# A change to a kernel

A Trainium2 kernel in raw Bass. Each change is traced through the code before it is run; then its result is given, and at the end why.

## The inputs

From the reference program:

~~~python
D_MODEL = 1024
BATCH = 1
SEQ = 128
DEPTH = 2
DEC_BATCH = 1
DEC_SEQ = 256
PAST_LEN = 128
GRID_W = 64
CHUNK = 128
Q_BLOCK = 128
SGU_GROUPS = 4
SGU_WIDTH = 256
MLA_HEADS = 4
MLA_Q_LORA = 256
MLA_KV_LORA = 128
MLA_NOPE = 64
MLA_ROPE = 32
MLA_V = 64
NA_HEADS = 4
NA_HEAD_DIM = 64
NA_WIN_ROWS = 8
NA_WIN_COLS = 16
DIFF_HEADS = 4
DIFF_QK_DIM = 64
DIFF_V_DIM = 2 * DIFF_QK_DIM
N_BRANCHES = 4
PEER_HEADS = 8
PEER_N_KEYS = 128
PEER_N_EXPERTS = PEER_N_KEYS * PEER_N_KEYS
PEER_KEY_DIM = 256
PEER_TOPK = 16
PEER_TOKEN_BLOCK = 128
ROPE_THETA = 10000.0
LN_EPS = 1e-6
NEG_BIG = -1e30
DEEPNORM_ALPHA = (2 * DEPTH) ** 0.25
DEEPNORM_BETA = (8 * DEPTH) ** -0.25
SPLITS = (SGU_WIDTH, SGU_WIDTH,
          MLA_Q_LORA, MLA_KV_LORA, MLA_ROPE,
          NA_HEADS * NA_HEAD_DIM, NA_HEADS * NA_HEAD_DIM, NA_HEADS * NA_HEAD_DIM,
          DIFF_HEADS * 2 * DIFF_QK_DIM, DIFF_HEADS * 2 * DIFF_QK_DIM, DIFF_HEADS * DIFF_V_DIM)
IN_WIDTH = sum(SPLITS)
~~~

The reference program's inputs, by name, type and shape:

~~~text
x_prompt: float32 [1, 128, 1024]
x_sample: float32 [1, 256, 1024]
cache_mla_ckv: float32 [1, 2, 128, 128]
cache_mla_krope: float32 [1, 2, 128, 32]
cache_na_k: float32 [1, 2, 128, 4, 64]
cache_na_v: float32 [1, 2, 128, 4, 64]
cache_diff_k: float32 [1, 2, 128, 4, 128]
cache_diff_v: float32 [1, 2, 128, 4, 128]
c: float32 [1, 1024]
c_ctx: float32 [1024]
w_mod: float32 [2, 1024, 6144]
b_mod: float32 [2, 6144]
w_in: float32 [2, 1024, 3232]
sgu_norm_g: float32 [2, 256]
sgu_w: float32 [2, 4, 128, 128]
sgu_b: float32 [2, 4, 128]
mla_q_norm_g: float32 [2, 256]
mla_w_uq: float32 [2, 256, 384]
mla_kv_norm_g: float32 [2, 128]
mla_w_ukv: float32 [2, 128, 512]
na_rpb: float32 [2, 4, 15, 31]
diff_lambda_q1: float32 [2, 64]
diff_lambda_k1: float32 [2, 64]
diff_lambda_q2: float32 [2, 64]
diff_lambda_k2: float32 [2, 64]
diff_norm_g: float32 [2, 128]
w_branch_a: float32 [2, 256, 1024]
w_branch_b: float32 [2, 256, 1024]
w_branch_c: float32 [2, 256, 1024]
w_branch_d: float32 [2, 512, 1024]
w_gate: float32 [2, 1024, 4096]
b_gate: float32 [2, 4096]
w_out: float32 [2, 1024, 1024]
ln1_g: float32 [2, 1024]
ln1_b: float32 [2, 1024]
peer_w_q: float32 [2, 1024, 2048]
peer_subkeys: float32 [2, 8, 2, 128, 128]
peer_u: float32 [2, 16384, 1024]
peer_v: float32 [2, 16384, 1024]
ln2_g: float32 [2, 1024]
ln2_b: float32 [2, 1024]
~~~

## The kernel

This version passes the check below. Parts that the changes do not touch are left out, as marked.

~~~python
from contextlib import ExitStack
import math
import numpy as np
import concourse.bass as bass
from concourse import mybir
F32 = mybir.dt.float32
I32 = mybir.dt.int32
U32 = mybir.dt.uint32
ALU = mybir.AluOpType
ACT = mybir.ActivationFunctionType
AX = mybir.AxisListType
P = 128
D = 1024
KD = D // P
DEPTH = 2
NT = 3
GRID_W = 64
EPS = 1e-6
ALPHA = (2 * DEPTH) ** 0.25
HEADS = 4
NOPE, ROPE, MV = 64, 32, 64
MQK = NOPE + ROPE
NA_D = 64
DQK, DV = 64, 128
PH, TOPK, NKEYS = 8, 16, 128
NEXP = NKEYS * NKEYS
KSEL = PH * TOPK
NEG_BIG = -1e30
LOWEST = -3.0e38
IN_W = 3232
AU, AV, CQ, CKV, KR, NQ, NK, NV, DQ, DK, DVO = 0, 256, 512, 768, 896, 928, 1184, 1440, 1696, 2208, 2720
C_CKV, C_KR, C_NK, C_NV, C_DK, C_DV, C_W = 0, 128, 160, 416, 672, 1184, 1696
OUT_A, OUT_B, OUT_C, OUT_D = 0, 256, 512, 768
# ... lines 34 to 36 left out
W_SLOT = 4 * 512
W_RING = 3
TT_FIRST = [0, 3, 7, 11]
B_NQ, B_NK, B_DQ, B_DK, TT_BLOCKS = 3, 5, 7, 11, 15
TT_SRC = [[CQ, CQ + 128, CKV], [NQ, NQ + 128, NK, NK + 128],
          [DQ + 128 * i for i in range(4)], [DK + 128 * i for i in range(4)]]
TT_CACHE = {0: [(2, C_CKV)], 1: [(2, C_NK), (3, C_NK + 128)], 3: [(i, C_DK + 128 * i) for i in range(4)]}
BRANCH_K = [2, 2, 2, 4]
HEAD_LAG = 2
P_BUFS = 6
S_UQ, S_UKV, S_SW, S_W = 0, 768, 1280, 1792
STAGES = [(0, (0,)), (0, (1, 2)), (1, (0,)), (1, (1, 2))]
LATENT, CONTEXT = (1, 3), (0, 2)
EXPERT_TILES = [(0, 0), (0, 1), (0, 2), (1, 0), (1, 1), (1, 2)]
TILE_NO = {lt: n for n, lt in enumerate(EXPERT_TILES)}
PAIR = 2
STEPS = KSEL // PAIR
ALL_STEPS = STEPS * len(EXPERT_TILES)
ALL_EXPERTS = PAIR * ALL_STEPS
LAG_GELU, LAG_WTS, LAG_DIAG, LAG_SUM = 1, 2, 3, 4
V_LAG = 6
SMALL = 8
TIGHT = (0, 3)
U_SMALL, V_SMALL, U_MORE, V_MORE = 4, 7, 5, 3
RINGS = U_SMALL + V_SMALL
MORE_AT = 15232
SHARE = [2, 4, 4, 2, 4, 4]
def by_vector(e):
    k, every = e % KSEL, SHARE[e // KSEL]
    return k >= 2 * LAG_SUM and k % every == every - 1
# ... lines 67 to 70 left out
def sums_before(e, vector):
    return sum(by_vector(i) == vector for i in range(e))
def row_slots(small, more, first_small, first_more):
    slot, use, before, last = [], [], [], {}
    for e in range(ALL_EXPERTS):
        n, k = e // KSEL, e % KSEL
        names = [first_small + i for i in range(small)] + ([first_more + i for i in range(more)] if n not in TIGHT else [])
        s = names[k % len(names)]
        slot.append(s)
        use.append(1 + sum(1 for x in slot[:-1] if x == s))
        before.append(last.get(s))
        last[s] = e
    return slot, use, before
U_SLOT, U_USE, U_BEFORE = row_slots(U_SMALL, U_MORE, 0, RINGS)
V_SLOT, V_USE, V_BEFORE = row_slots(V_SMALL, V_MORE, U_SMALL, RINGS + U_MORE)
M_BANKS = 6
HEAD_GROUPS = 2
HG = PH // HEAD_GROUPS
TOPK_PIECES = 15
BEST_PIECE = 11
def spread(ap, axis, n):
    shape = list(ap.shape)
    shape[axis] = n
    return ap.broadcast_to(shape)
def heads_of(m):
    return [(i, kind, h) for kind in "BCD" for i in range(len(STAGES[m][1])) for h in range(HEADS)]
def head_step(m, w):
    heads = heads_of(m)
    scores = [("s", m, w, n) for n in range(2 if heads[w][1] == "D" else 1)] if w < len(heads) else []
    pt = [("pt", m, w - HEAD_LAG)] if 0 <= w - HEAD_LAG < len(heads) else []
    o = [("o", m, w - HEAD_LAG - 1)] if w > HEAD_LAG else []
    return scores, pt + o
# ... lines 103 to 115 left out
def gates_first(m):
    return [("gate", m, 0, n) for n in range(4)]
def middle_order(m):
    heads = heads_of(m)
    per = len(heads) // 3
    for w in range(len(heads) + HEAD_LAG + 1):
        p = min(w // per, 2)
        i = w - p * per
        scores, rest = head_step(m, w)
        if i == 0:
# ... lines 126 to 129 left out
            for n, x in enumerate(late):
                share[wait + n * (steps - wait) // len(late)].append(x)
        yield from scores
        yield from share[i]
        yield from rest
def mod_stage(l):
    return CONTEXT[l]
def modt(l, j):
    return ("modt", mod_stage(l), j, l)
def mod_by_vector(l, j):
    return 4 <= j < (12 if l == 0 else 10)
def mod_items(l, parts):
    out, parts = [], list(parts)
    for n, j in enumerate(parts):
        if mod_by_vector(l, j):
            out += [("macc", mod_stage(l), j, k, l) for k in range(2)] + [modt(l, j)]
        else:
            out += [("mod", mod_stage(l), j, l)] + ([modt(l, parts[n - 1])] if n else [])
    return out if mod_by_vector(l, parts[-1]) else out + [modt(l, parts[-1])]
def stage_items(m):
    l, tiles = STAGES[m]
    T = len(tiles)
    blocks = T + (m in LATENT)
    out = [("begin", m)]
    if m in CONTEXT:
        out += mod_items(l, range(4))
    out += [("hT", m, i, q) for i in range(T) for q in range(2)]
    for j in range(7):
        out += [("proj", m, j, i) for i in range(T)]
        if m in CONTEXT and j < 6:
            out += mod_items(l, [4 + j])
    out += [("norms", m)] + gates_first(m)
    out += [("sgu", m, i) for i in range(T)]
    out += [("tt", m, i, g) for i in range(blocks) for g in range(4) if i < T or g in TT_CACHE]
    out += [("mq", m, i) for i in range(T)]
    out += [("kv", m, b) for b in range(blocks)]
    out += [("mqt", m, i) for i in range(T)]
    out += [("mkt", m, b) for b in range(blocks)]
    out += list(middle_order(m)) + [("outs", m)] + branch_items(m, 3)
    out += [("mix", m, j, i) for j in range(2) for i in range(T)]
    for i in range(T):
        out += [("ln1", m, i)] + [("h2T", m, i, q) for q in range(2)]
    out += [("h2", m, i, q) for i in range(T) for q in range(2)]
    for c in range(16):
        out.append(("pq", m, c))
        if m in CONTEXT and c == 3:
            out += mod_items(l, [10]) + mod_items(l, [11])
    out += [("ps", m, i, q) for i in range(T) for q in range(4)]
    out += [("topk", m, i, g, n) for i in range(T) for g in range(HEAD_GROUPS) for n in range(TOPK_PIECES)]
    return out
WORK = [x for m in range(len(STAGES)) for x in stage_items(m)]
PLACE = {x: n for n, x in enumerate(WORK)}
def cost(x):
    T = len(STAGES[x[1]][1])
    return {"mod": 7, "modt": 1, "macc": 6, "hT": 1, "proj": 7, "norms": 12 * T, "gate": 1.8 * T, "sgu": 1, "tt": 1,
            "mq": 2, "kv": 1, "mqt": 1, "mkt": 1, "s": 1.5, "pt": 1, "o": 1, "ot": 1, "br": 0.6 * T, "outs": 8, "gb": 1.5,
            "mix": 7, "ln1": 9, "h2T": 2, "h2": 1, "pq": 1.8 * T, "ps": 1, "topk": 2.5}.get(x[0], 0)
def deal(first, last, steps):
    total = sum(cost(x) for x in WORK[first:last])
    out, done, n = [], 0.0, first
    for i in range(len(steps)):
        while n < last and done < total * (i + 1) / len(steps):
            done += cost(WORK[n])
            n += 1
        out.append(n)
    return out
def schedule():
    at = [0] * (ALL_STEPS + LAG_SUM)
    begin = [PLACE[("begin", m)] for m in range(4)] + [len(WORK)]
    spare = 12
    for m in CONTEXT:
        lo = STEPS * TILE_NO[(STAGES[m][0], 0)]
        start = LAG_SUM if m else 0
        body = range(lo + start, lo + STEPS)
        first = begin[m + 1] if m else PLACE[("topk", m, 0, 1, 2)]
        for n in range(lo, lo + start):
            at[n] = begin[m + 1]
        for n, place in zip(body, deal(first, PLACE[("topk", m + 1, 0, 0, 0)], body)):
            at[n] = place
        first, last = PLACE[("topk", m + 1, 0, 1, 2)], begin[min(m + 3, 4)]
        body = range(lo + STEPS, lo + 3 * STEPS - spare if m == 0 else lo + STEPS + 20)
        for n, place in zip(body, deal(first, last, body)):
            at[n] = place
        for n in range(body.stop, lo + 3 * STEPS + LAG_SUM):
            at[n] = last
    assert at == sorted(at)
    return at
def finish_items(n):
    return [("fsum", n)] + [("fg", n, q) for q in range(2)] + [("fin", n)] + [("fl", n, q) for q in range(4)]
def program():
    at, g, out = schedule(), 0, []
    for place in range(len(WORK) + 1):
        while g < len(at) and at[g] <= place:
            out.append(("step", g))
            if g >= STEPS and g % STEPS == LAG_SUM - 1:
                out += finish_items(g // STEPS - 1)
            g += 1
        out += WORK[place:place + 1]
    return out
PROGRAM = program()
EXPERT_WORK = ("step", "fsum", "fg", "fin", "fl")
FIXED_BY = {"proj": "a", "gate": "a", "sgu": "v", "mq": "v", "kv": "a", "mqt": "v", "mkt": "a", "pt": "a", "ot": "a",
# ... lines 232 to 246 left out
NO_PSUM = ("begin", "macc", "norms", "outs", "ln1_rows", "ln1", "topk", "step", "fsum", "fin")
ITEMS = [x for x in PROGRAM if x[0] not in NO_PSUM]
INDEX = {x: n for n, x in enumerate(ITEMS)}
EVAC_BY = [evacuator(x) for x in ITEMS]
EVAC_COUNT = []
# ... lines 252 to 255 left out
ROWS = [x[1:] for x in WORK if x[0] == "s"]
ROW_NO = {x: n for n, x in enumerate(ROWS)}
LOCAL = {x: n - ROW_NO[(x[0], 0, 0)] for n, x in enumerate(ROWS)}
D_HEADS = [x for x in ROWS if heads_of(x[0])[x[1]][1] == "D" and x[2] == 0]
C_HEADS = [x for x in ROWS if heads_of(x[0])[x[1]][1] == "C" and x[0] in LATENT]
SLOTS = []
for _x in WORK:
# ... lines 263 to 267 left out
    elif _x[0] == "proj" and _x[3] == 0:
        SLOTS += [("in", _m, _x[2], k) for k in range(2)]
    elif _x[0] == "sgu" and _x[2] == 0:
        SLOTS += [("small", _m)]
    elif _x[0] == "gate" and _x[3] % 4 == 0:
        SLOTS += [("gate", _m, _x[2], _x[3] // 4, k) for k in range(2)]
    elif _x[0] == "br" and _x[3] % 4 == 0:
        SLOTS += [("branch", _m, _x[2], _x[3] // 4)]
    elif _x[0] == "mix" and _x[3] == 0:
        SLOTS += [("out", _m, _x[2], k) for k in range(2)]
    elif _x[0] == "pq" and _x[2] % 4 == 0:
        SLOTS += [("pq", _m, _x[2] // 4, k) for k in range(2)]
    elif _x[0] == "ps" and _x[2:] == (0, 0):
        SLOTS += [("sub", _m)]
SLOT_OF = {s: n for n, s in enumerate(SLOTS)}
def last_item(s):
    m, T = s[1], len(STAGES[s[1]][1])
    if s[0] == "mod":
        return ("modt" if mod_by_vector(s[2], s[3]) else "mod", m, s[3], s[2])
    if s[0] == "in":
        return ("proj", m, s[2], T - 1)
    if s[0] == "small":
        return ("kv", m, T - 1 + (m in LATENT))
    if s[0] == "gate":
        return ("gate", m, s[2], 4 * s[3] + 3)
    if s[0] == "branch":
        return ("br", m, s[2], 4 * s[3] + 3)
    if s[0] == "out":
        return ("mix", m, s[2], T - 1)
    if s[0] == "pq":
        return ("pq", m, 4 * s[2] + 3)
    return ("ps", m, T - 1, 3)
PACK = ([("mod", j, k) for j in range(12) for k in range(2)] + [("in", j, k) for j in range(7) for k in range(2)] + [("small",)]
        + [("gate", b, h, k) for b in range(4) for h in range(2) for k in range(2)]
        + [("branch", b, h) for b in range(4) for h in range(2)] + [("out", j, k) for j in range(2) for k in range(2)]
        + [("pq", j, k) for j in range(4) for k in range(2)] + [("sub",)])
PACK_OF = {s: n for n, s in enumerate(PACK)}
def slot_width(s):
    if s[0] == "small":
        return S_W
    if s[0] == "branch":
        return BRANCH_K[s[2]] * 512
    if s[0] == "in":
        return 4 * min(512, IN_W - 512 * s[2])
    return W_SLOT
class Views:
    def __init__(self, work, words, T):
        latent = T == 2
        N, blocks = T * P, T + latent
        keys = blocks * P
        at = [0]
        def take(n):
            at[0] += n
            return at[0] - n
        def region(o, n):
            assert o + n <= words
            return work[:, o:o + n]
        self.T, self.N, self.blocks = T, N, blocks
        self.hT = region(take(KD * N), KD * N).rearrange("p (k n) -> p k n", k=KD)
# ... lines 327 to 362 left out
            self.PB = [region(o + P * r, P) for r in range(P_BUFS)]
            o = take(2 * P)
            self.PT = [region(o + P * r, P).rearrange("p (b n) -> p b n", b=1) for r in range(2)]
        self.outT = [region(o, n * N).rearrange("p (k n) -> p k n", k=n) for o, n in zip(outT, BRANCH_K)]
        self.xn = region(to, T * D).rearrange("p (t d) -> p t d", t=T)
        self.gains = region(po, D)
        self.ln1 = region(po + D, 2 * D)
        self.qT = region(po, 16 * N).rearrange("p (c n) -> p c n", c=16)
        end = po + 16 * N
        self.S = [region(end + 2048 * i, 2048).rearrange("p (c n) -> p c n", c=16) for i in range(T)]
        end += T * 2048
        self.cand, self.eq = region(end, 2048), region(end + 2048, 2048)
        end += 4096
        self.v16 = region(end, 256).rearrange("p (c k) -> p c k", c=16)
        self.i16f = region(end + 256, 256).rearrange("p (c k) -> p c k", c=16)
        self.best = region(end + 512, 128).rearrange("p (h k) -> p h k", h=PH)
        self.selA, self.selB = region(end + 640, 128), region(end + 768, 128)
        assert end + 896 <= MORE_AT and (latent or at[0] <= MORE_AT)
        self.end = at[0]
M_WORDS = 25952
def build(nc, a, outs):
    with ExitStack() as ctx:
        def sb(name, words, dt=F32):
            return ctx.enter_context(nc.sbuf_tensor(name, [P, words], dt))
        def sem(name):
            return ctx.enter_context(nc.semaphore(name))
        x = sb("x", NT * D)[:, :].rearrange("p (t d) -> p t d", t=NT)
# ... lines 390 to 394 left out
        wring = sb("wring", W_RING * W_SLOT)
        stat = sb("stat", 256)
        pstat = sb("pstat", 32)
        work = sb("work", M_WORDS)
# ... lines 399 to 401 left out
        experts = sb("experts", NT * KSEL, I32)
        h2a = sb("h2a", D)
        acc = sb("acc", D)
        wdiag = sb("wdiag", SMALL * P)[:, :].rearrange("p (j n) -> p j n", j=SMALL)
        dots = sb("dots", SMALL)
        acts = sb("acts", SMALL)
        wts = sb("wts", SMALL)
        ring = sb("ring", RINGS * D)
        psum = ctx.enter_context(nc.psum_tensor("psum", [P, 8, 512], F32))
        ident = consts[:, K_ID:K_ID + P]
        ones = consts[:, K_ON:K_ON + 1]
        by_size = {T: Views(work, M_WORDS, T) for T in (1, 2)}
        VIEW = [by_size[len(tiles)] for _, tiles in STAGES]
        def row(s):
            return ring[:, s * D:(s + 1) * D] if s < RINGS else work[:, MORE_AT + (s - RINGS) * D:MORE_AT + (s - RINGS + 1) * D]
        def h2_of(t):
            return h2a[:, :] if t == 0 else by_size[2].h2[:, t - 1, :]
        setup_loaded, silu_done = sem("setup_loaded"), sem("silu_done")
        psum_full, dve_evac, act_evac, probs_ready = sem("psum_full"), sem("dve_evac"), sem("act_evac"), sem("probs_ready")
        w_ready = [sem(f"w_ready{i}") for i in range(W_RING)]
        half_used = sem("half_used")
        rows_in, cache_in, bias_in, ln1_in = (sem(n) for n in ("rows_in", "cache_in", "bias_in", "ln1_in"))
        stored, y_stored = sem("stored"), sem("y_stored")
        dve_step = sem("dve_step")
        macc_ready, xn_ready, norms_ready, new_ready, kb_ready = (
            sem(n) for n in ("macc_ready", "xn_ready", "norms_ready", "new_ready", "kb_ready"))
        cols_ready = sem("cols_ready")
        lam_in, lam_out, sq_in, sq_out, psq_in, psq_out = (sem(n) for n in ("lam_in", "lam_out", "sq_in", "sq_out", "psq_in", "psq_out"))
        negmax_ready, weights_ready = sem("negmax_ready"), sem("weights_ready")
        outs_ready, merge_done, x_ready = sem("outs_ready"), sem("merge_done"), sem("x_ready")
        best_ready, gate_exp, experts_ready = sem("best_ready"), sem("gate_exp"), sem("experts_ready")
        got = [sem(f"got{i}") for i in range(RINGS + U_MORE + V_MORE)]
        dots_ready, gelu_ready, wts_ready, diags_made, rows_added, rows_acc = (
            sem(n) for n in ("dots_ready", "gelu_ready", "wts_ready", "diags_made", "rows_added", "rows_acc"))
        sums_ready, sums_free = sem("sums_ready"), sem("sums_free")
        def bank(name):
            return psum[:, INDEX[name] % M_BANKS, :]
        def full(eng, name):
            eng.wait_ge(psum_full, INDEX[name] + 1)
        def evacuated(eng, name):
            n = INDEX[name]
            eng.wait_ge({"v": dve_evac, "a": act_evac, "p": probs_ready}[EVAC_BY[n]], probs_count(name) if EVAC_BY[n] == "p" else EVAC_COUNT[n])
        def probs_count(name):
            return ROW_NO[name[1:]] + 1
        def all_evacuated(eng, names_):
            for who in "va":
                last = [n for n in names_ if EVAC_BY[INDEX[n]] == who]
                if last:
                    evacuated(eng, max(last, key=lambda n: INDEX[n]))
        def key_blocks(m):
            return list(range(VIEW[m].blocks))
        with nc.Block() as block:
            @block.sync
            def _(sp):
                for t in range(NT):
                    src = a["x_prompt"][0] if t == 0 else a["x_sample"][0, (t - 1) * P:t * P, :]
                    sp.dma_start(x[:, t, :], src).then_inc(setup_loaded, 16)
                sp.dma_start(consts[:, :], a["consts"]).then_inc(setup_loaded, 16)
                sp.dma_start(silu, a["cond"]).then_inc(setup_loaded, 16)
                for l in range(DEPTH):
                    sp.dma_start(cols[:, l, :], a["cols"][l]).then_inc(setup_loaded, 16)
                for n, s in enumerate(SLOTS):
                    if n >= W_RING:
                        before = SLOTS[n - W_RING]
                        if before[0] == "in" and before[3] == 0:
                            sp.wait_ge(half_used, 7 * before[1] + before[2] + 1)
                        else:
                            full(sp, last_item(before))
                    base, width = n % W_RING * W_SLOT, slot_width(s)
                    l, key = (s[2], (s[0],) + s[3:]) if s[0] == "mod" else (STAGES[s[1]][0], (s[0],) + s[2:])
                    sp.dma_start(wring[:, base:base + width], a["wpack"][l, PACK_OF[key], :, 0:width])\
                        .then_inc(w_ready[n % W_RING], 16)
                for n, (l, t) in enumerate(EXPERT_TILES):
                    if l == DEPTH - 1:
                        sp.wait_ge(x_ready, n + 1)
                        sp.dma_start(outs[0][0] if t == 0 else outs[1][0, (t - 1) * P:t * P, :], x[:, t, :]).then_inc(y_stored, 16)
                sp.wait_ge(y_stored, 16 * NT)
                sp.wait_ge(stored, 16 * 6 * DEPTH)
            @block.tensor
            def _(pe):
                pe.wait_ge(setup_loaded, 16 * 7)
                pe.wait_ge(silu_done, 1)
                def slot(s, k):
                    n = SLOT_OF[s]
                    pe.wait_ge(w_ready[n % W_RING], 16 * (n // W_RING + 1))
                    base, width = n % W_RING * W_SLOT, slot_width(s)
                    return wring[:, base:base + width].rearrange("p (k n) -> p k n", k=k)
                def room(name):
                    if INDEX[name] >= M_BANKS:
                        evacuated(pe, ITEMS[INDEX[name] - M_BANKS])
                    return bank(name)
                def expert_step(g):
                    p = g - LAG_SUM
                    if p < 0:
                        return
                    for e in range(PAIR * p, PAIR * (p + 1)):
                        if by_vector(e):
                            continue
                        if e % KSEL == 0 and e:
                            pe.wait_ge(sums_free, e // KSEL)
                        pe.wait_ge(got[V_SLOT[e]], 16 * V_USE[e])
                        pe.wait_ge(diags_made, SUM_NO[e] + 1)
                        for q in range(2):
                            last = nc.tensor.matmul(psum[:, 6 + q, :], wdiag[:, SUM_NO[e] % SMALL, :], row(V_SLOT[e])[:, 512 * q:512 * (q + 1)],
                                                    start=(e % KSEL == 0), stop=False)
                        last.then_inc(rows_added, 1)
# ... lines 508 to 527 left out
                for it in PROGRAM:
# ... lines 529 to 534 left out
                    T, N = v.T, v.N
# ... lines 536 to 543 left out
                    elif kind == "modt":
# ... lines 545 to 549 left out
                        else:
                            pe.wait_ge(macc_ready, 8 * it[3] + j - 3)
                        for n in range(4):
                            if not by_vector_:
# ... lines 554 to 559 left out
                    elif kind in ("hT", "h2T"):
                        i, q = it[2:]
                        out = room(it)
                        pe.wait_ge(xn_ready, 2 * sum(len(t_) for _, t_ in STAGES[:m]) + (T if kind == "h2T" else 0) + i + 1)
                        for k in range(4):
                            last = nc.tensor.transpose(out[:, k * P:(k + 1) * P], v.xn[:, i, (4 * q + k) * P:(4 * q + k + 1) * P], ident)
# ... lines 566 to 690 left out
                    elif kind == "pt":
# ... lines 692 to 694 left out
                        if what == "D":
                            pe.wait_ge(weights_ready, D_HEADS.index((m, w, 0)) + 1)
                        else:
                            pe.wait_ge(probs_ready, ROW_NO[(m, w, 0)] + 1)
# ... lines 699 to 713 left out
                            last = nc.tensor.matmul(out[:, 0:P if what == "D" else 64], v.PT[w % 2][:, b, :], val,
                                                    start=(b == 0), stop=(b == v.blocks - 1))
# ... lines 716 to 764 left out
            def _(act):
                act.wait_ge(setup_loaded, 16 * 7)
                nc.scalar.activation(silu, silu, ACT.Silu).then_inc(silu_done, 1)
                def taken(ins):
                    return ins.then_inc(act_evac, 1)
                sq, psq = [0], [0]
                def square_roots(width, scale):
                    sq[0] += 1
                    act.wait_ge(sq_in, sq[0])
                    nc.scalar.activation(stat[:, 16:16 + width], stat[:, 0:width], ACT.Sqrt,
                                         bias=consts[:, K_EPS:K_EPS + 1], scale=scale).then_inc(sq_out, 1)
                def expert_step(g):
                    p = g - LAG_GELU
                    if 0 <= p < ALL_STEPS:
                        act.wait_ge(dots_ready, PAIR * (p + 1))
                        s = PAIR * p % SMALL
                        nc.scalar.activation(acts[:, s:s + PAIR], dots[:, s:s + PAIR], ACT.Gelu).then_inc(gelu_ready, 1)
                    p = g - LAG_DIAG
                    if 0 <= p < ALL_STEPS:
                        act.wait_ge(wts_ready, p + 1)
                        for e in range(PAIR * p, PAIR * (p + 1)):
                            if by_vector(e):
                                continue
                            d = SUM_NO[e]
                            if d >= SMALL:
                                act.wait_ge(rows_added, d - SMALL + 1)
                            nc.scalar.activation(wdiag[:, d % SMALL, :], ident, ACT.Identity, scale=wts[:, e % SMALL:e % SMALL + 1])\
                                .then_inc(diags_made, 1)
# ... lines 793 to 806 left out
                def shift_scale(it, sh, sc):
                    kind, m, i, q = it
                    l, tiles = STAGES[m]
                    c = min(tiles[0], 1)
                    full(act, it)
                    evacuated(act, modt(l, 3 if kind == "hT" else 9))
                    for k in range(4):
                        n = 4 * q + k
                        last = nc.scalar.activation(VIEW[m].hT[:, n, i * P:(i + 1) * P], bank(it)[:, k * P:(k + 1) * P], ACT.Identity,
                                                    bias=modT[l][:, sh + n, c:c + 1], scale=modT[l][:, sc + n, c:c + 1])
                    taken(last)
                for it in PROGRAM:
# ... lines 819 to 824 left out
                    T, N = v.T, v.N
# ... lines 826 to 857 left out
                    elif kind == "norms":
                        square_roots(3 * T, 1.0)
                        if m in CONTEXT:
# ... lines 861 to 863 left out
                            for n, (c, width) in enumerate([(CKV, 128), (KR, 32), (NK, 256), (NV, 256), (DK, 512), (DVO, 512)]):
                                act.dma_start(outs[2 + n][l], v.proj[:, 0, c:c + width]).then_inc(stored, 16)
                    elif kind == "gate":
                        b, n = it[2:]
# ... lines 868 to 923 left out
                    elif kind == "ln1_rows":
                        full(act, ("ot", m, 3, 3))
                        act.dma_start(v.ln1, a["rows"][l:l + 1, R_L1G:R_W].broadcast_to([P, 2 * D])).then_inc(ln1_in, 16)
                    elif kind == "gb":
                        full(act, it)
# ... lines 929 to 942 left out
                    elif kind == "topk" and it[4] == BEST_PIECE:
                        t = tiles[it[2]]
                        act.wait_ge(best_ready, HEAD_GROUPS * TILE_NO[(l, t)] + it[3] + 1)
                        gt = gates[:, t * KSEL + it[3] * HG * TOPK:t * KSEL + (it[3] + 1) * HG * TOPK]
                        nc.scalar.activation(gt, gt, ACT.Exp).then_inc(gate_exp, 1)
            @block.vector
            def _(dve):
                dve.wait_ge(setup_loaded, 16 * 7)
                steps = [0]
                def step(ins):
                    steps[0] += 1
                    ins.then_inc(dve_step, 1)
                def sync():
                    dve.wait_ge(dve_step, steps[0])
                def link(ins):
                    step(ins)
                    sync()
                def taken(ins):
                    return ins.then_inc(dve_evac, 1)
                sq, psq = [0], [0]
                def roots(width):
                    sync()
                    sq[0] += 1
                    dve.sem_inc(sq_in, 1)
                    dve.wait_ge(sq_out, sq[0])
                    link(nc.vector.reciprocal(stat[:, 32:32 + width], stat[:, 16:16 + width]))
                bn = stat[:, 160:256]
                def mean_var(slot_, src, width):
                    nb = (width + 511) // 512
                    part = bn[:, 12 * (slot_ % 3):12 * (slot_ % 3) + 6 * nb]
                    for i in range(nb):
                        step(nc.vector.bn_stats(part[:, 6 * i:6 * i + 6], src[:, i * (width // nb):(i + 1) * (width // nb)]))
                    sync()
                    link(nc.vector.bn_aggr(bn[:, 36 + 2 * slot_:38 + 2 * slot_], part))
                    step(nc.vector.tensor_copy(stat[:, slot_:slot_ + 1], bn[:, 37 + 2 * slot_:38 + 2 * slot_]))
                def expert_step(g):
                    if g < ALL_STEPS:
                        l, t = EXPERT_TILES[g // STEPS]
                        if g % STEPS == 0:
                            m = [n for n, (l_, ts) in enumerate(STAGES) if l_ == l and t in ts][0]
                            evacuated(dve, ("h2", m, STAGES[m][1].index(t), 0))
                            evacuated(dve, ("h2", m, STAGES[m][1].index(t), 1))
                        for e in range(PAIR * g, PAIR * (g + 1)):
                            u = row(U_SLOT[e])
                            dve.wait_ge(got[U_SLOT[e]], 16 * U_USE[e])
                            nc.vector.tensor_tensor_reduce(u, u, h2_of(t), 1.0, 0.0, ALU.mult, ALU.add,
                                                           dots[:, e % SMALL:e % SMALL + 1]).then_inc(dots_ready, 1)
                    p = g - LAG_WTS
                    if 0 <= p < ALL_STEPS:
                        e = PAIR * p
                        s, tk = e % SMALL, EXPERT_TILES[e // KSEL][1] * KSEL + e % KSEL
                        dve.wait_ge(gelu_ready, p + 1)
                        if e >= SMALL:
                            dve.wait_ge(diags_made, sums_before(e - SMALL + PAIR, False))
                        if e >= SMALL and sums_before(e - SMALL + PAIR, True):
                            dve.wait_ge(rows_acc, sums_before(e - SMALL + PAIR, True))
                        nc.vector.tensor_tensor(wts[:, s:s + PAIR], acts[:, s:s + PAIR], gates[:, tk:tk + PAIR], ALU.mult).then_inc(wts_ready, 1)
                    p = g - LAG_SUM
                    if 0 <= p < ALL_STEPS:
                        for e in range(PAIR * p, PAIR * (p + 1)):
                            if by_vector(e):
                                add_row(e)
                def add_row(e):
                    n, w, v_row = e // KSEL, wts[:, e % SMALL:e % SMALL + 1], row(V_SLOT[e])
                    dve.wait_ge(wts_ready, e // PAIR + 1)
                    dve.wait_ge(got[V_SLOT[e]], 16 * V_USE[e])
                    if SUM_NO[e] == sums_before(KSEL * n, True):
                        if n:
                            dve.wait_ge(sums_ready, n)
                        ins = nc.vector.tensor_scalar(acc[:, :], v_row, w, None, ALU.mult)
                    else:
                        dve.wait_ge(rows_acc, SUM_NO[e])
                        ins = nc.vector.scalar_tensor_tensor(out=acc[:, :], in0=v_row, scalar=w, in1=acc[:, :], op0=ALU.mult, op1=ALU.add)
                    ins.then_inc(rows_acc, 1)
# ... lines 1017 to 1056 left out
                def normalised(m, i, k):
                    nc.vector.tensor_scalar(VIEW[m].xn[:, i, :], x[:, STAGES[m][1][i], :], bn[:, 36 + 2 * k:37 + 2 * k], stat[:, 32 + k:33 + k],
                                            ALU.subtract, ALU.mult).then_inc(xn_ready, 1)
                def shift_scale(it, sh, sc):
                    kind, m, i, q = it
                    l, tiles = STAGES[m]
                    c = min(tiles[0], 1)
                    full(dve, it)
                    evacuated(dve, modt(l, 3 if kind == "hT" else 9))
                    for k in range(4):
                        n = 4 + k
                        last = nc.vector.tensor_scalar(VIEW[m].hT[:, n, i * P:(i + 1) * P], bank(it)[:, k * P:(k + 1) * P],
                                                       modT[l][:, sc + n, c:c + 1], modT[l][:, sh + n, c:c + 1], ALU.mult, ALU.add)
                    taken(last)
                def mod_products(m, j, half, l):
                    v = VIEW[m]
                    if half == 0:
                        full(dve, modt(l, j - 1))
                    n = SLOT_OF[("mod", m, l, j, half)]
                    dve.wait_ge(w_ready[n % W_RING], 16 * (n // W_RING + 1))
                    w = wring[:, n % W_RING * W_SLOT:(n % W_RING + 1) * W_SLOT].rearrange("p (k n) -> p k n", k=4)
                    for k in range(4):
                        for c in range(2):
                            s_ = silu[:, 4 * half + k, c:c + 1]
                            if half == 0 and k == 0:
                                ins = nc.vector.tensor_scalar(v.modacc[:, c, :], w[:, k, :], s_, None, ALU.mult)
                            else:
                                dve.wait_ge(dve_step, steps[0] - 1)
                                ins = nc.vector.scalar_tensor_tensor(out=v.modacc[:, c, :], in0=w[:, k, :], scalar=s_,
                                                                     in1=v.modacc[:, c, :], op0=ALU.mult, op1=ALU.add)
                            step(ins)
                    if half == 1:
                        sync()
                        dve.sem_inc(macc_ready, 1)
                def rotate(dst, src, t, groups, half, kc, ks, hold):
                    cs = spread(consts[:, kc + (t - 1) * half:kc + t * half].unsqueeze(1), 1, groups)
                    sn = spread(consts[:, ks + (t - 1) * half:ks + t * half].unsqueeze(1), 1, groups)
                    x1, x2 = src[:, :, 0:half], src[:, :, half:2 * half]
                    bufs = [hold[:, i * groups * half:(i + 1) * groups * half].rearrange("p (g n) -> p g n", g=groups) for i in range(4)]
                    for b_, (u, w) in zip(bufs, [(x1, cs), (x2, sn), (x2, cs), (x1, sn)]):
                        step(nc.vector.tensor_tensor(b_, u, w, ALU.mult))
                    sync()
                    step(nc.vector.tensor_tensor(dst[:, :, 0:half], bufs[0], bufs[1], ALU.subtract))
                    return nc.vector.tensor_tensor(dst[:, :, half:2 * half], bufs[2], bufs[3], ALU.add)
                def norms(m):
                    v, (l, tiles) = VIEW[m], STAGES[m]
                    T = v.T
# ... lines 1104 to 1138 left out
                    if m in CONTEXT:
# ... lines 1140 to 1150 left out
                        link(nc.vector.tensor_scalar(rows[:, R_DG:R_DG + P], rows[:, R_DG:R_DG + P], cols[:, l, C_LI + 1:C_LI + 2], None, ALU.mult))
                def ln1(m, i):
                    v, (l, tiles) = VIEW[m], STAGES[m]
                    xt = x[:, tiles[i], :]
                    if i == 0:
                        dve.wait_ge(ln1_in, 16 * (m + 1))
                    mean_var(0, xt, D)
                    roots(1)
                    link(nc.vector.scalar_tensor_tensor(out=xt, in0=xt, scalar=bn[:, 36:37], in1=v.ln1[:, 0:D], op0=ALU.subtract, op1=ALU.mult))
                    link(nc.vector.scalar_tensor_tensor(out=xt, in0=xt, scalar=stat[:, 32:33], in1=v.ln1[:, D:2 * D], op0=ALU.mult, op1=ALU.add))
                    mean_var(0, xt, D)
                    roots(1)
                    normalised(m, i, 0)
# ... lines 1164 to 1183 left out
                def top_experts(m, i, g):
# ... lines 1185 to 1225 left out
                    link(nc.vector.tensor_scalar(selA, selA, cols[:, l, C_LO:C_LO + 1], None, ALU.add))
                    nc.vector.tensor_copy(experts[:, t * KSEL + n0:t * KSEL + n0 + HG * TOPK], selA).then_inc(experts_ready, 1)
                    dve.wait_ge(gate_exp, HEAD_GROUPS * TILE_NO[(l, t)] + g + 1)
                    link(nc.vector.tensor_reduce(stat[:, 0:HG], gt, AX.X, ALU.add))
                    link(nc.vector.reciprocal(stat[:, 32:32 + HG], stat[:, 0:HG]))
                    link(nc.vector.tensor_tensor(gt, gt, spread(stat[:, 32:32 + HG].unsqueeze(2), 2, TOPK), ALU.mult))
                    yield
                for l in range(DEPTH):
# ... lines 1234 to 1236 left out
                    c = cols[:, l, C_BG:C_BG + 32]
                    nc.vector.tensor_scalar(c, c, 0.5, None, ALU.mult).then_inc(cols_ready, 1)
                sync()
                choosing = {}
                for it in PROGRAM:
# ... lines 1242 to 1247 left out
                    T, N = v.T, v.N
                    if kind == "begin":
                        if l:
                            dve.wait_ge(x_ready, max(TILE_NO[(l - 1, t)] for t in tiles) + 1)
                        for i in range(T):
                            mean_var(i, x[:, tiles[i], :], D)
# ... lines 1254 to 1320 left out
                    elif kind == "s":
# ... lines 1322 to 1327 left out
                        if what == "C" and m in LATENT:
# ... lines 1329 to 1335 left out
                            evacuated(dve, it)
                            nc.vector.tensor_reduce(nm, v.nbs[:, c % 2, :], AX.X, ALU.max, negate=True).then_inc(negmax_ready, 1)
                        else:
                            link(nc.vector.tensor_reduce(nm, bank(it)[:, 0:nk], AX.X, ALU.max, negate=True))
                            nc.vector.tensor_scalar(nm, nm, (MQK if what == "B" else 64) ** -0.5, None, ALU.mult).then_inc(negmax_ready, 1)
                    elif kind == "pt":
                        w = it[2]
# ... lines 1343 to 1421 left out
            def _(pool):
                pool.wait_ge(setup_loaded, 16 * 7)
                def ask(table, e, slot):
                    at = EXPERT_TILES[e // KSEL][1] * KSEL + e % KSEL
                    index = bass.IndirectOffsetOnAxis(ap=experts[:, at:at + 1], axis=0)
                    pool.indirect_dma_start(row(slot), None, a[table], index).then_inc(got[slot], 16)
                def ask_v(e):
                    b = V_BEFORE[e]
                    if b is not None:
                        pool.wait_ge(rows_acc if by_vector(b) else rows_added, SUM_NO[b] + 1)
                    ask("peer_v", e, V_SLOT[e])
                v_next = 0
                for e in range(ALL_EXPERTS):
                    if e % (HG * TOPK) == 0:
                        if e % KSEL == 0 and e // KSEL - 1 in TIGHT:
                            for v_next in range(v_next, e):
                                ask_v(v_next)
                            v_next = e
                        pool.wait_ge(experts_ready, e // (HG * TOPK) + 1)
                    if U_BEFORE[e] is not None:
                        pool.wait_ge(dots_ready, U_BEFORE[e] + 1)
# ... lines 1443 to 1448 left out
_OUTS = [(1, 128, 1024), (1, 256, 1024), (2, 128, 128), (2, 128, 32), (2, 128, 256), (2, 128, 256), (2, 128, 512), (2, 128, 512)]
_SHAPES = [(1, 128, 1024), (1, 256, 1024), (1, 2, 128, 128), (1, 2, 128, 32), (1, 2, 128, 4, 64), (1, 2, 128, 4, 64),
           (1, 2, 128, 4, 128), (1, 2, 128, 4, 128)]
def shape_constants():
# ... lines 1453 to 1458 left out
    c[:, K_MA:K_MA + 256] = np.tile(np.where(inside, 0.0, NEG_BIG), (2, 4))
# ... lines 1460 to 1471 left out
def pack_weights(v):
    pack = np.zeros((DEPTH, len(PACK), P, W_SLOT), np.float32)
    def put(key, block):
        pack[:, PACK_OF[key], :, 0:block.shape[-1]] = block
    def rows_of(w, col, width, k0, nk):
        block = w[:, k0 * P:(k0 + nk) * P, col:col + width].reshape(DEPTH, nk, P, width)
        return block.transpose(0, 2, 1, 3).reshape(DEPTH, P, nk * width)
    for key in PACK:
        if key[0] in ("mod", "in", "out", "pq"):
# ... lines 1481 to 1516 left out
def kernel(**inputs):
    import concourse.bacc as _bacc
    from concourse.bass_utils import run_bass_kernel_spmd as _run
    nc = _bacc.Bacc("TRN2", target_bir_lowering=False, num_devices=1)
    arrays = {f"in_{n}": w for n, w in layouts({k: np.asarray(w) for k, w in inputs.items()}).items()}
    a = {n[3:]: nc.dram_tensor(n, w.shape, F32, kind="ExternalInput").ap() for n, w in arrays.items()}
    outs = [nc.dram_tensor(f"out_{i}", s, F32, kind="ExternalOutput").ap() for i, s in enumerate(_OUTS)]
    build(nc, a, outs)
    r = _run(nc, [arrays], core_ids=[0])
    return tuple(r.results[0][f"out_{i}"].reshape(s) for i, s in enumerate(_SHAPES))
~~~

## The check

Each version is built for the chip and then run in the instruction-level simulator with its race detector on. The run must end, and the outputs must be finite and agree with the reference within bounds. A version can fail by a data race, a semaphore race, a deadlock, NaN or inf, wrong values, a read of memory that it has not written, or a refusal by the build. The simulator fills memory that was never written with NaN and refuses most reads of bytes that still belong to an earlier tile.

## Change 1, to the kernel above

~~~diff
--- before.py
+++ after.py
@@ -84,7 +84,7 @@
 U_SLOT, U_USE, U_BEFORE = row_slots(U_SMALL, U_MORE, 0, RINGS)
 V_SLOT, V_USE, V_BEFORE = row_slots(V_SMALL, V_MORE, U_SMALL, RINGS + U_MORE)
 M_BANKS = 6
-HEAD_GROUPS = 2
+HEAD_GROUPS = 4
 HG = PH // HEAD_GROUPS
 TOPK_PIECES = 15
 BEST_PIECE = 11
@@ -156,8 +156,8 @@
     out += [("hT", m, i, q) for i in range(T) for q in range(2)]
     for j in range(7):
         out += [("proj", m, j, i) for i in range(T)]
-        if m in CONTEXT and j < 6:
-            out += mod_items(l, [4 + j])
+        if m in CONTEXT:
+            out += ([modt(l, 3 + j)] if j else []) + ([("macc", m, 4 + j, k, l) for k in range(2)] if j < 6 else [])
     out += [("norms", m)] + gates_first(m)
     out += [("sgu", m, i) for i in range(T)]
     out += [("tt", m, i, g) for i in range(blocks) for g in range(4) if i < T or g in TT_CACHE]
@@ -177,13 +177,24 @@
     out += [("ps", m, i, q) for i in range(T) for q in range(4)]
     out += [("topk", m, i, g, n) for i in range(T) for g in range(HEAD_GROUPS) for n in range(TOPK_PIECES)]
     return out
-WORK = [x for m in range(len(STAGES)) for x in stage_items(m)]
+def work():
+    stages = [stage_items(m) for m in range(len(STAGES))]
+    first = stages[0].index(("topk", 0, 0, 1, 0))
+    stages[0], late = stages[0][:first], stages[0][first:]
+    early = stages[1].index(("norms", 1))
+    head, stages[1] = stages[1][:early], stages[1][early:]
+    step, mixed = -(-len(late) // (len(head) - 5)), list(head[:5])
+    for n, x in enumerate(head[5:]):
+        mixed += [x] + late[step * n:step * (n + 1)]
+    assert set(late) < set(mixed)
+    return stages[0] + mixed + stages[1] + stages[2] + stages[3]
+WORK = work()
 PLACE = {x: n for n, x in enumerate(WORK)}
 def cost(x):
     T = len(STAGES[x[1]][1])
     return {"mod": 7, "modt": 1, "macc": 6, "hT": 1, "proj": 7, "norms": 12 * T, "gate": 1.8 * T, "sgu": 1, "tt": 1,
             "mq": 2, "kv": 1, "mqt": 1, "mkt": 1, "s": 1.5, "pt": 1, "o": 1, "ot": 1, "br": 0.6 * T, "outs": 8, "gb": 1.5,
-            "mix": 7, "ln1": 9, "h2T": 2, "h2": 1, "pq": 1.8 * T, "ps": 1, "topk": 2.5}.get(x[0], 0)
+            "mix": 7, "ln1": 9, "h2T": 2, "h2": 1, "pq": 1.8 * T, "ps": 1, "topk": 5 / HEAD_GROUPS}.get(x[0], 0)
 def deal(first, last, steps):
     total = sum(cost(x) for x in WORK[first:last])
     out, done, n = [], 0.0, first
@@ -201,7 +212,7 @@
         lo = STEPS * TILE_NO[(STAGES[m][0], 0)]
         start = LAG_SUM if m else 0
         body = range(lo + start, lo + STEPS)
-        first = begin[m + 1] if m else PLACE[("topk", m, 0, 1, 2)]
+        first = begin[m + 1] if m else PLACE[("topk", m, 0, 1, 3)]
         for n in range(lo, lo + start):
             at[n] = begin[m + 1]
         for n, place in zip(body, deal(first, PLACE[("topk", m + 1, 0, 0, 0)], body)):
@@ -280,6 +291,15 @@
     elif _x[0] == "ps" and _x[2:] == (0, 0):
         SLOTS += [("sub", _m)]
 SLOT_OF = {s: n for n, s in enumerate(SLOTS)}
+HEAD_SLOTS = W_RING + RINGS * D // W_SLOT
+HEAD_LAST = max(n for n, s in enumerate(SLOTS) if s[1] == 0)
+W_PLACE, W_USE, W_BEFORE, _last = [], [], [], {}
+for _n, _s in enumerate(SLOTS):
+    _p = _n % (HEAD_SLOTS if _n <= HEAD_LAST else W_RING)
+    W_PLACE.append(_p)
+    W_USE.append(1 + W_PLACE[:-1].count(_p))
+    W_BEFORE.append(_last.get(_p))
+    _last[_p] = _n
 def last_item(s):
     m, T = s[1], len(STAGES[s[1]][1])
     if s[0] == "mod":
@@ -311,7 +331,7 @@
         return 4 * min(512, IN_W - 512 * s[2])
     return W_SLOT
 class Views:
-    def __init__(self, work, words, T):
+    def __init__(self, work, words, T, under):
         latent = T == 2
         N, blocks = T * P, T + latent
         keys = blocks * P
@@ -369,15 +389,17 @@
         self.ln1 = region(po + D, 2 * D)
         self.qT = region(po, 16 * N).rearrange("p (c n) -> p c n", c=16)
         end = po + 16 * N
-        self.S = [region(end + 2048 * i, 2048).rearrange("p (c n) -> p c n", c=16) for i in range(T)]
-        end += T * 2048
-        self.cand, self.eq = region(end, 2048), region(end + 2048, 2048)
-        end += 4096
-        self.v16 = region(end, 256).rearrange("p (c k) -> p c k", c=16)
-        self.i16f = region(end + 256, 256).rearrange("p (c k) -> p c k", c=16)
-        self.best = region(end + 512, 128).rearrange("p (h k) -> p h k", h=PH)
-        self.selA, self.selB = region(end + 640, 128), region(end + 768, 128)
-        assert end + 896 <= MORE_AT and (latent or at[0] <= MORE_AT)
+        scores, cands = end, end + T * 2048
+        small = cands + 2048
+        if under:
+            scores, cands, small = 19296, 21344, 14272
+        assert HG * 256 <= 1024 and (latent or at[0] <= 14272) and (under or small + 896 <= MORE_AT)
+        self.S = [region(scores + 2048 * i, 2048).rearrange("p (c n) -> p c n", c=16) for i in range(T)]
+        self.cand, self.eq = region(cands, 1024), region(cands + 1024, 1024)
+        self.v16 = region(small, 256).rearrange("p (c k) -> p c k", c=16)
+        self.i16f = region(small + 256, 256).rearrange("p (c k) -> p c k", c=16)
+        self.best = region(small + 512, 128).rearrange("p (h k) -> p h k", h=PH)
+        self.selA, self.selB = region(small + 640, 128), region(small + 768, 128)
         self.end = at[0]
 M_WORDS = 25952
 def build(nc, a, outs):
@@ -410,15 +432,19 @@
         psum = ctx.enter_context(nc.psum_tensor("psum", [P, 8, 512], F32))
         ident = consts[:, K_ID:K_ID + P]
         ones = consts[:, K_ON:K_ON + 1]
-        by_size = {T: Views(work, M_WORDS, T) for T in (1, 2)}
-        VIEW = [by_size[len(tiles)] for _, tiles in STAGES]
+        VIEW = [Views(work, M_WORDS, len(tiles), m == 0) for m, (_, tiles) in enumerate(STAGES)]
         def row(s):
             return ring[:, s * D:(s + 1) * D] if s < RINGS else work[:, MORE_AT + (s - RINGS) * D:MORE_AT + (s - RINGS + 1) * D]
+        def weights(n, width):
+            p = W_PLACE[n]
+            if p < W_RING:
+                return wring[:, p * W_SLOT:p * W_SLOT + width]
+            return ring[:, (p - W_RING) * W_SLOT:(p - W_RING) * W_SLOT + width]
         def h2_of(t):
-            return h2a[:, :] if t == 0 else by_size[2].h2[:, t - 1, :]
+            return h2a[:, :] if t == 0 else VIEW[LATENT[0]].h2[:, t - 1, :]
         setup_loaded, silu_done = sem("setup_loaded"), sem("silu_done")
         psum_full, dve_evac, act_evac, probs_ready = sem("psum_full"), sem("dve_evac"), sem("act_evac"), sem("probs_ready")
-        w_ready = [sem(f"w_ready{i}") for i in range(W_RING)]
+        w_ready = [sem(f"w_ready{i}") for i in range(HEAD_SLOTS)]
         half_used = sem("half_used")
         rows_in, cache_in, bias_in, ln1_in = (sem(n) for n in ("rows_in", "cache_in", "bias_in", "ln1_in"))
         stored, y_stored = sem("stored"), sem("y_stored")
@@ -461,16 +487,15 @@
                 for l in range(DEPTH):
                     sp.dma_start(cols[:, l, :], a["cols"][l]).then_inc(setup_loaded, 16)
                 for n, s in enumerate(SLOTS):
-                    if n >= W_RING:
-                        before = SLOTS[n - W_RING]
+                    if W_BEFORE[n] is not None:
+                        before = SLOTS[W_BEFORE[n]]
                         if before[0] == "in" and before[3] == 0:
                             sp.wait_ge(half_used, 7 * before[1] + before[2] + 1)
                         else:
                             full(sp, last_item(before))
-                    base, width = n % W_RING * W_SLOT, slot_width(s)
+                    width = slot_width(s)
                     l, key = (s[2], (s[0],) + s[3:]) if s[0] == "mod" else (STAGES[s[1]][0], (s[0],) + s[2:])
-                    sp.dma_start(wring[:, base:base + width], a["wpack"][l, PACK_OF[key], :, 0:width])\
-                        .then_inc(w_ready[n % W_RING], 16)
+                    sp.dma_start(weights(n, width), a["wpack"][l, PACK_OF[key], :, 0:width]).then_inc(w_ready[W_PLACE[n]], 16)
                 for n, (l, t) in enumerate(EXPERT_TILES):
                     if l == DEPTH - 1:
                         sp.wait_ge(x_ready, n + 1)
@@ -483,9 +508,8 @@
                 pe.wait_ge(silu_done, 1)
                 def slot(s, k):
                     n = SLOT_OF[s]
-                    pe.wait_ge(w_ready[n % W_RING], 16 * (n // W_RING + 1))
-                    base, width = n % W_RING * W_SLOT, slot_width(s)
-                    return wring[:, base:base + width].rearrange("p (k n) -> p k n", k=k)
+                    pe.wait_ge(w_ready[W_PLACE[n]], 16 * W_USE[n])
+                    return weights(n, slot_width(s)).rearrange("p (k n) -> p k n", k=k)
                 def room(name):
                     if INDEX[name] >= M_BANKS:
                         evacuated(pe, ITEMS[INDEX[name] - M_BANKS])
@@ -976,6 +1000,11 @@
                     link(nc.vector.bn_aggr(bn[:, 36 + 2 * slot_:38 + 2 * slot_], part))
                     step(nc.vector.tensor_copy(stat[:, slot_:slot_ + 1], bn[:, 37 + 2 * slot_:38 + 2 * slot_]))
                 def expert_step(g):
+                    p = g - LAG_SUM
+                    if 0 <= p < ALL_STEPS:
+                        for e in range(PAIR * p, PAIR * (p + 1)):
+                            if by_vector(e):
+                                add_row(e)
                     if g < ALL_STEPS:
                         l, t = EXPERT_TILES[g // STEPS]
                         if g % STEPS == 0:
@@ -997,11 +1026,6 @@
                         if e >= SMALL and sums_before(e - SMALL + PAIR, True):
                             dve.wait_ge(rows_acc, sums_before(e - SMALL + PAIR, True))
                         nc.vector.tensor_tensor(wts[:, s:s + PAIR], acts[:, s:s + PAIR], gates[:, tk:tk + PAIR], ALU.mult).then_inc(wts_ready, 1)
-                    p = g - LAG_SUM
-                    if 0 <= p < ALL_STEPS:
-                        for e in range(PAIR * p, PAIR * (p + 1)):
-                            if by_vector(e):
-                                add_row(e)
                 def add_row(e):
                     n, w, v_row = e // KSEL, wts[:, e % SMALL:e % SMALL + 1], row(V_SLOT[e])
                     dve.wait_ge(wts_ready, e // PAIR + 1)
@@ -1073,8 +1097,8 @@
                     if half == 0:
                         full(dve, modt(l, j - 1))
                     n = SLOT_OF[("mod", m, l, j, half)]
-                    dve.wait_ge(w_ready[n % W_RING], 16 * (n // W_RING + 1))
-                    w = wring[:, n % W_RING * W_SLOT:(n % W_RING + 1) * W_SLOT].rearrange("p (k n) -> p k n", k=4)
+                    dve.wait_ge(w_ready[W_PLACE[n]], 16 * W_USE[n])
+                    w = weights(n, W_SLOT).rearrange("p (k n) -> p k n", k=4)
                     for k in range(4):
                         for c in range(2):
                             s_ = silu[:, 4 * half + k, c:c + 1]
~~~

### Trace

1. The diff, hunk by hunk.
 - `HEAD_GROUPS = 4`: HG goes from 4 to 2. It touches topk pieces, `experts_ready`, `gate_exp`, `best_ready`.
 - `stage_items`: in CONTEXT stages, `modt(3+j)` moves behind `proj j`, followed by the two `macc` items of 4+j.
 - `work()`: topk groups 1 to 3 of stage 0 are mixed into the proj items of stage 1.
 - `cost`, `schedule`: the topk piece cost becomes 5/4; the range over which the first expert steps are dealt now starts at piece 3.
 - `W_PLACE`, `W_USE`, `W_BEFORE`: stage 0 weights rotate over 8 places, later ones over 3.
 - `Views(..., under)`: stage 0 puts its scores at 19296, cand at 21344, small at 14272; cand and eq shrink to 1024.
 - `VIEW` per stage, `weights(n, width)`, eight `w_ready` semaphores.
 - SP, PE and DVE weight waits use the new tables; DVE `add_row` moves to the front of its expert step.

2. Groups. `pool.wait_ge(experts_ready, e // (HG * TOPK) + 1)` now waits every 32 experts: e=0 needs 1, e=32 needs 2, e=128 needs 5. Each `top_experts` run increments once, four per tile, so the counts agree. The body of the generator is partly left out, so its piece count under HG=2 cannot be formed here.

3. `work()`. The head of stage 1 is 1 begin + 4 hT + 14 proj = 19 items. Late pieces are 3·15 = 45; `step` = ceil(45/14) = 4, so 12 of the 14 proj items take them all. Can an expert step outrun its group on the DVE? Step 16 is the first that needs group 1. The 64 steps are dealt over nearly all of stage 1, so step 16 falls near a quarter of it, while group 1 ends after about 4 of the 14 proj items. No cycle there.

4. `add_row` first. At step g it handles experts 2g-8 and 2g-7. Their `wts` were made in step g-2. The visible slot waits (`U_BEFORE`, `V_BEFORE`) point to dots and sums of earlier steps; part of the pool loop is left out. The write of `wts` at step g waits `rows_acc` for experts below 2g-10, which were added by step g-1. `ins.then_inc(rows_acc, 1)` still closes the chain on `acc`. That holds in the new order.

5. Weight places. RINGS·D/W_SLOT = 11·1024/2048 = 5, so HEAD_SLOTS = 8. Assuming the usual entries per PACK key, stage 0 has 24+14+1+16+8+4+8+1 = 76 slots, 0 to 75. Slot 75 ("sub") goes to place 3, ring words 0 to 2047, which are gather rows 0 and 1. Could the gather of e=0 overwrite "sub" while `ps` still reads it? The gather waits `experts_ready` 1, which follows topk group 0; its wait on the `ps` evacuations is in left-out lines of `top_experts`. It stays undecided.
 Slot 76 is at 76 % 3 = 1 and `W_BEFORE[76]` = 73, slot 77 follows 74, slot 78 follows 72. `W_USE` counts per place, so `16 * W_USE[n]` matches the DMA increments across the change of rotation.

6. The views. Scores 19296 to 21343, cand and eq 21344 to 23391, small 14272 to 15167, below MORE_AT = 15232. The context layout is asserted to end by 14272. Whether proj, xn or cache of the latent view cross these words depends on left-out lines of `__init__`. Tile 1 gathers into the MORE rows wait for `experts_ready` 5, after all groups of stage 0.

7. The moved `modt` in stage 0. New order: proj 0, macc 4 (k=0,1), proj 1, modt 4, macc 5, ..., proj 6, modt 9. `full(dve, modt(l, j - 1))` before macc 5 names modt 4, which stands before it. `macc_ready` for modt j is `8*l + j - 3`, still in order. The DVE and PE agree on this chain.

8. Now the weight loader with the same order. SP issues loads strictly in SLOTS order, and a load waits `full(sp, last_item(before))`. For a vector "mod" slot `last_item` gives `("modt", m, j, l)`, because its last read is the DVE's, and only `modt` proves it done. Does any proj need a load that waits for a `modt` now placed behind that proj?
 In stage 0, eight places: with a = slot of `in 0, k=0`, the list is in0k0 a, in0k1 a+1, mod4k0 a+2, mod4k1 a+3, in1k0 a+4, in1k1 a+5, mod5k0 a+6, mod5k1 a+7, in2k0 a+8, in2k1 a+9, mod6k0 a+10. mod4k0 is reused by a+10 (mod6k0), wanted by macc 6 after proj 2, and modt 4 is ahead of that. Stage 0 is clear.

9. Stage 2, layer 1, is also CONTEXT. Its slots have n > HEAD_LAST, so `_p = _n % W_RING` with W_RING = 3. The SLOTS lines for "mod" and "macc" are left out; `SLOT_OF[("mod", m, l, j, half)]` shows that both halves have slots, and WORK order puts them at macc 4, between proj 0 and proj 1. Then `W_BEFORE` is three back:
 - a+3 (mod4k1) waits for a, in0k0: `half_used`, met in proj 0.
 - a+4 (in1k0) waits for a+1, in0k1: proj 0 full, met.
 - a+5 (in1k1) waits for a+2, mod4k0: `mod_by_vector(1, 4)` is true as 4 <= 4 < 10, so SP waits for `psum_full` to reach modt(1,4).
 The PE walks PROGRAM in order: `proj(2,1,0)` comes first, then `modt(1,4)`. proj 1 contracts both halves of its input weights and waits in `slot` for `pe.wait_ge(w_ready[W_PLACE[n]], 16 * W_USE[n])` of in1k1. That increment comes only from the DMA SP is holding back.

10. Is there a way out of that circle? macc 4 can finish on the DVE, but SP does not look at `macc_ready`. `psum_full` is awaited at `INDEX[modt(1,4)] + 1`, later than proj 1, and the PE cannot pass proj 1. The Trainium skill says that each engine has its own instruction stream and synchronizes only through semaphores, so nothing else lets the PE skip ahead. Before the change `mod_items(l, [4 + j])` put modt 4 between macc 4 and proj 1, so the same three-place ring worked. PE waits for SP and SP waits for PE.

11. Remaining places. The five extra `w_ready` semaphores stay within the 256 on the core, of which some are reserved. `h2_of` through `VIEW[LATENT[0]]` has the layout of stage 3 too, since both have T=2 and `under` false.

12. Ranking. The possible overlaps in steps 5 and 6 rest on unseen lines. The circle in stage 2 holds on every schedule, given the WORK-order placement of the macc weight slots. The eight-place rotation covers the lag of `modt` in stage 0, but the three-place ring of stage 2 does not. The forecast is a deadlock at proj 1 of stage 2, between the SP load of its second half and the PE's modt 4.

Verdict before the run: it deadlocks (chance of passing: 6 in 100).

### Result

The version deadlocked.

~~~text
DeadlockException: Deadlock detected!
simulate(): machine quiescent with 24 timeline(s) still parked — deadlock:
  Core 0: SP waits for PE, PE waits for SP.
  Core 0: SP is stuck at I-334 (DMACopy, kernel.py:498): psum_full (Sem102) is 426 and must be >= 428. PE I-3822 (Matmult, kernel.py:604) would add 1, but comes 3 instructions after I-3819, where PE is stuck; 429 more instructions would add to it.
  Core 0: PE is stuck at I-3819 (Matmult, kernel.py:604): w_ready0 (Sem106) is 496 and must be >= 512. SP I-334 (DMACopy, kernel.py:498) would add 16, but SP is stuck at it; 38 more instructions would add to it.
  Core 0: DVE is stuck at I-15588 (TensorTensor, kernel.py:1291): psum_full (Sem102) is 426 and must
~~~

## Trying a fix

Step 9 found it: SP I-334 wants `psum_full` 428 (modt(1,4)) at 426; PE I-3819, in proj 1, wants `w_ready0` 512 at 496. The DVE line is cut. SP should await `macc_ready` after the DVE's last read; this keeps the lagging `modt`.

~~~diff
--- before.py
+++ after.py
@@ -492,4 +492,6 @@
                         if before[0] == "in" and before[3] == 0:
                             sp.wait_ge(half_used, 7 * before[1] + before[2] + 1)
+                        elif before[0] == "mod" and mod_by_vector(before[2], before[3]):
+                            sp.wait_ge(macc_ready, 8 * before[2] + before[3] - 3)
                         else:
                             full(sp, last_item(before))
~~~

macc 4 precedes proj 1 and syncs before its increment, so count 9 frees both mod 4 slots without the PE. The load for proj 2 then needs macc 5, which needs only modt 4 after proj 1. Counts 1 to 8 and 9 to 14 match the formula. SP may see later increments, but all come from the DVE in order. Left-out reads of work regions could still hide a race after stage 2; a pass seems likelier. Chance of passing: 80 in 100.

The patched version passed the check.

The run confirms that the last-reader wait ends the cycle and that no second fault shows in the simulator; the patched version was not run on a chip. It cures the fault and keeps the late `modt` in stage 2, giving up nothing visible. "needs only modt 4" is false: `mod_products` also waits for `w_ready`. That I-3819 lies in proj 1 and 428 is modt 4 rests partly on left-out lines.

## Why change 1 failed

The rule is from the code: a load may not wait for an item that can run only after the load's own consumer. SP and the PE are both in-order streams, so one such wait is enough. Before the change, `mod_items(l, [4 + j])` put modt 4 ahead of proj 1, which protected the same three-place ring. The Trainium skill's architecture page has the engines synchronise only through semaphores, so a chip would hang too; that was not run.

The trace in hindsight. Step 9 decided it, and step 10 closed the circle; both hold. Step 9 rested on left-out SLOTS lines for "mod". A recount supports its placement: in1k1 is slot 141, which is the 32nd use of place 0. Step 8 says that "only `modt` proves it done", but `macc_ready`, raised after `sync()` once both halves are read, proves it as well, and the patched version relies on that. Step 8's clearance of the eight-place stage 0 fits, since the deadlock came only in stage 2. The doubts of steps 5 and 6 rested on left-out lines; the patched version keeps that ring and layout, and the simulator found no fault there, which settles nothing about a chip.

To carry over. When items are reordered around a small rotating weight ring, recount for every ring size in use whether a slot's release wait names an item that can now run only after the consumer of the next load into that place. Wait for the slot's true last reader, here the DVE's `macc`.
